# A change to a kernel

A Trainium2 kernel in raw Bass. Each change is traced through the code before it is run; then its result is given, and at the end why.

## The inputs

From the reference program:

~~~python
D_MODEL = 1024
BATCH = 1
SEQ = 256
DEPTH = 2
GRID_W = 64
CTX_LEN = 256
ATTN_HEADS = 4
ATTN_HEAD_DIM = 64
ATTN_V_DIM = 2 * ATTN_HEAD_DIM
ATTN_WIDTH = ATTN_HEADS * ATTN_V_DIM
CONV_WIDTH = D_MODEL // 4
CONV_K = 3
POOL_WIDTH = D_MODEL // 4
POOL_WINDOWS = (2, 4, 8, 16)
POOL_GROUPS = len(POOL_WINDOWS)
POOL_GROUP_DIM = POOL_WIDTH // POOL_GROUPS
MIX_WIDTH = ATTN_WIDTH + CONV_WIDTH + POOL_WIDTH
D_FF = 2816
ROPE_BASE = 10000.0
Q_BLOCK = 128
N_MOD = 9
EPS = 1e-6
COL_SIZES = (ATTN_WIDTH, ATTN_WIDTH, ATTN_WIDTH, CONV_WIDTH, CONV_WIDTH, CONV_WIDTH, POOL_WIDTH)
COL_SPLITS = tuple(int(v) for v in np.cumsum(COL_SIZES)[:-1])
IN_COLS = sum(COL_SIZES)
kernel_name = "hymba_diffattn_conv_pool_macaron_dit"
_drawn_inputs = setup_inputs
def setup_inputs(seed: int = 0) -> dict:
    key = jax.random.key(seed)
    ks = jax.random.split(key, 20)
    def n(k, shape, s):
        return jax.random.normal(k, shape, jnp.float32) * s
    return {
        "x": n(ks[0], (BATCH, SEQ, D_MODEL), 1.0),
        "c": n(ks[1], (BATCH, D_MODEL), 1.0),
        "ctx": n(ks[2], (BATCH, CTX_LEN, D_MODEL), 1.0),
        "c_ctx": n(ks[3], (D_MODEL,), 1.0),
        "norm_w": 1.0 + n(ks[4], (DEPTH, 3, D_MODEL), 0.1),
        "w_mod": n(ks[5], (DEPTH, D_MODEL, N_MOD * D_MODEL), 0.5 * D_MODEL ** -0.5),
        "b_mod": n(ks[6], (DEPTH, N_MOD * D_MODEL), 0.02),
        "ffn1_w_gu": n(ks[7], (DEPTH, D_MODEL, 2 * D_FF), D_MODEL ** -0.5),
        "ffn1_w_down": n(ks[8], (DEPTH, D_FF, D_MODEL), D_FF ** -0.5),
        "ffn2_w_gu": n(ks[9], (DEPTH, D_MODEL, 2 * D_FF), D_MODEL ** -0.5),
        "ffn2_w_down": n(ks[10], (DEPTH, D_FF, D_MODEL), D_FF ** -0.5),
        "w_in": n(ks[11], (DEPTH, D_MODEL, IN_COLS), D_MODEL ** -0.5),
        "w_out": n(ks[12], (DEPTH, MIX_WIDTH, D_MODEL), MIX_WIDTH ** -0.5),
        "q_norm_w": 1.0 + n(ks[13], (DEPTH, ATTN_HEAD_DIM), 0.1),
        "k_norm_w": 1.0 + n(ks[14], (DEPTH, ATTN_HEAD_DIM), 0.1),
        "lambda_qk": n(ks[15], (DEPTH, 4, ATTN_HEAD_DIM), 0.1),
        "subln_w": 1.0 + n(ks[16], (DEPTH, ATTN_V_DIM), 0.1),
        "conv_w": n(ks[17], (DEPTH, CONV_K, CONV_WIDTH), CONV_K ** -0.5),
        "pool_w": n(ks[18], (DEPTH, POOL_GROUPS, POOL_GROUP_DIM, POOL_GROUP_DIM), POOL_GROUP_DIM ** -0.5),
        "pool_scale": 1.0 + n(ks[19], (DEPTH, POOL_WIDTH), 0.1),
    }
def setup_inputs(seed=0):
    import zlib
    import numpy as np
    out = dict(_drawn_inputs(seed))
    spreads = {}
    factors = {'q_norm_w': 5.227, 'k_norm_w': 5.438, 'lambda_qk': 8.0, 'pool_scale': 3.214}
    for name, (base, spread) in spreads.items():
        noise = np.random.default_rng([zlib.crc32(name.encode()), seed]).standard_normal(out[name].shape)
        drawn = base * np.exp(spread * noise) if base else spread * noise
        out[name] = __import__('jax').numpy.asarray(drawn.astype(out[name].dtype))
    for name, factor in factors.items():
        out[name] = (out[name] * factor).astype(out[name].dtype)
    return out
~~~

## The kernel

This version passes the check below. Parts that the changes do not touch are left out, as marked.

~~~python
import math
from contextlib import ExitStack
import numpy as np
import concourse.bass as bass
from concourse import mybir
from concourse.alu_op_type import AluOpType as ALU
F32, F32R = mybir.dt.float32, mybir.dt.float32r
ACT = mybir.ActivationFunctionType
AX = mybir.AxisListType
P = 128
D = 1024
DC = D // P
S = 256
T = 2 * S
DEPTH = 2
F_FF = 2816
FC = F_FF // P
# ... lines 18 to 27 left out
RING = 5
SPL = 4
GU = 2 * FC
DN = FC
# ... lines 32 to 35 left out
OQ = CQ + CB
# ... lines 37 to 42 left out
NB = DEPTH * PER_LAYER
HN = D // 2
PAIRS = DC // 2
KQ = DC // 2
UNITS = DEPTH * N_MOD * 2
UC = HN // P * 2
# ... lines 49 to 51 left out
START_UNITS = 4
X_PARTS = 4
WARM = 9
SPARE_BANK = 2
EARLY_MODS = 2
ROWS_BANKS, TURN_BANKS = (5, 7), (6, 3)
# ... lines 58 to 72 stand in the diff
HALVES_DN = 5
DN_BANKS = ((0, 1, 2, 3), (4, 6, 7, 5))
FIRST = 3
FIRST_BANKS = ((0, 1, 2), (0, 1, 2), (5, 6, 7), (0, 1, 2), (0, 1, 2), (0, 1, 2))
STAT_BANK = (4, 3, 4, 3, 3, 4)
OUT_BANKS = ((4, 5, 6, 7), (0, 1, 2, 3))
# ... lines 79 to 82 left out
for _name, _n in (("c", DC * 2), ("norm_w", DEPTH * 3 * DC * 2), ("b_mod", DEPTH * N_MOD * DC * 2),
                  ("eps", 1), ("sel", 2), ("ones", P),
                  ("qw", DEPTH), ("kw", DEPTH), ("subln", DEPTH), ("conv", DEPTH * 2 * 3),
                  ("pscale", DEPTH * 2),
                  ("cos", S), ("sin", S), ("rcnt", 2 * S), ("halves", P),
                  ("ident", P), ("poolw", DEPTH * 2 * P)):
# ... lines 89 to 92 left out
NLAM = DEPTH * 4 * DH
def program(nc, wstream, wmod, cols, x_t, out):
    with ExitStack() as ctx:
        def sb(name, shape, dt=F32):
            return ctx.enter_context(nc.sbuf_tensor(name, shape, dt))
        def sem(name):
            return ctx.enter_context(nc.semaphore(name))
        cb = sb("cb", [P, 2, D])
        ring = ExitStack()
        raw = ring.enter_context(nc.sbuf_tensor("raw", [P, RING, BLK], F32))
        ring.close()
# ... lines 104 to 119 left out
        qh = heads.enter_context(nc.sbuf_tensor("qh", [P, 3, T], F32R))
        kh = heads.enter_context(nc.sbuf_tensor("kh", [P, 4, T], F32R))
        heads.close()
# ... lines 123 to 126 left out
        shared_b = sb("shared_b", [P, 4 * T])
        sil = shared_b[:, 0:2 * T].rearrange("p (a t) -> p a t", a=2)
        af = shared_b[:, 2 * T:4 * T].rearrange("p (a t) -> p a t", a=2)
        lnv = shared_b[:, 0:T]
        rstd = shared_b[:, T:2 * T]
        xt = shared_b[:, 2 * T:4 * T].rearrange("p (a t) -> p a t", a=4)
        rstd_last = shared_b[:, T + S:2 * T]
        gu_last = af[:, :, S:T]
        hidden = ExitStack()
        al = hidden.enter_context(nc.sbuf_tensor("al", [P, FC * T], F32R))
        ah = hidden.enter_context(nc.sbuf_tensor("ah", [P, FC * T], F32R))
        hidden.close()
        xh_last = al[:, 0:DC * T].rearrange("p (c t) -> p c t", c=DC)
        xl_last = al[:, DC * T:2 * DC * T].rearrange("p (c t) -> p c t", c=DC)
        hidden_last = ah[:, 0:2 * FC * S].rearrange("p (j v t) -> p j v t", j=FC, v=2)
        rounded = ExitStack()
        hid = rounded.enter_context(nc.sbuf_tensor("hid", [P, FC * T], F32))
        tlo = rounded.enter_context(nc.sbuf_tensor("tlo", [P, 4, KQ, 2, P], F32R))
        slo = rounded.enter_context(nc.sbuf_tensor("slo", [P, 3, KQ, P], F32R))
        thi = rounded.enter_context(nc.sbuf_tensor("thi", [P, 4, KQ, 2, P], F32R))
        shi = rounded.enter_context(nc.sbuf_tensor("shi", [P, 3, KQ, P], F32R))
        rounded.close()
        sums = ExitStack()
        sums.enter_context(nc.sbuf_tensor("sums_behind", [P, FC * T], F32))
# ... lines 151 to 160 stand in the diff
        wm0 = wm0_place.enter_context(nc.sbuf_tensor("wm0", [P, DC, 2, 2 * HN], F32))
        wm0_rows = wm0_place.enter_context(nc.sbuf_tensor("wm0_rows", [P, 2, EARLY_MODS * P], F32))
        lamk = wm0_place.enter_context(nc.sbuf_tensor("lamk", [P, NLAM], F32))
        lamt = wm0_place.enter_context(nc.sbuf_tensor("lamt", [P, 2, DH], F32))
        wm0_place.close()
        heads_low = ExitStack()
        kql = heads_low.enter_context(nc.sbuf_tensor("kql", [P, 8, T], F32R))
        heads_low.close()
        kq = sb("kq", [P, 8, T])
        vt = sb("vt", [P, 4, T])
        fifth = ExitStack()
        fifth.enter_context(nc.sbuf_tensor("five", [P, 5, T], F32))
        qh_last = fifth.enter_context(nc.sbuf_tensor("qh_last", [P, T], F32R))
        fifth.close()
        cx = sb("cx", [P, 8, T])
        out_squares = ExitStack()
        osq = out_squares.enter_context(nc.sbuf_tensor("osq", [P, 2, T], F32R))
        out_squares.close()
# ... lines 179 to 183 left out
        squares = ExitStack()
        sqh = squares.enter_context(nc.sbuf_tensor("sqh", [P, 2, T], F32R))
        sql = squares.enter_context(nc.sbuf_tensor("sql", [P, 2, T], F32R))
        squares.close()
# ... lines 188 to 202 left out
        ps = ctx.enter_context(nc.psum_tensor("ps", [P, 8, T], F32))
# ... lines 204 to 212 left out
        block_done = sem("block_done")
# ... lines 214 to 237 left out
        silu_done = sem("silu_done")
        mul_done = sem("mul_done")
# ... lines 240 to 293 left out
        x_sum = sem("x_sum")
        tsum_done = sem("tsum_done")
        thi_done = sem("thi_done")
        tlo_done = sem("tlo_done")
        wsum_done = sem("wsum_done")
# ... lines 299 to 309 stand in the diff
        def kq_high(b):
            return kh[:, b, :] if b < 4 else qh[:, b - 4, :] if b < 7 else qh_last[:, :]
        def width(m):
            return T if m < 5 else S
        def normed(d):
# ... lines 315 to 365 left out
        def idle_bank(p):
            return 6 + (p // 2 + 1) % 2
        def gu_bank(f, b):
            return FIRST_BANKS[3 * (f // 2) + 2 * (f % 2)][b] if b < FIRST else b % 4
        def seven(f, j):
# ... lines 371 to 376 stand in the diff
            return 2 * PAIRS * (u - START_UNITS)
        B_win = [PER_LAYER * l + FFN for l in range(DEPTH)]
        lam_init = [0.8 - 0.6 * math.exp(-0.3 * l) for l in range(DEPTH)]
        block = ctx.enter_context(nc.Block())
        @block.sync
        def _(sp):
# ... lines 383 to 405 left out
            for n in range(RING, NB):
                sp.wait_ge(block_done, n - RING + 1)
# ... lines 408 to 413 left out
        def _(pool):
# ... lines 415 to 433 left out
            def conv_pool_low(l):
                w = ntile(l)
                for k, c in enumerate(TAIL_CHUNKS[:4]):
# ... lines 437 to 439 left out
                    pool.tensor_tensor(xl[:, c, 0:w], cx[:, c, 0:w], xh32[:, c, 0:w], ALU.subtract)\
# ... lines 441 to 449 left out
        def _(act):
            x_sums = [0]
            def split(n):
                act.wait_ge(raw_in[n % RING], 16 * (n // RING + 1))
                if n >= SPL:
                    act.wait_ge(block_done, n - SPL + 1)
                act.activation(whi[:, n % SPL, :, :].rearrange("p a b -> p (a b)"), raw[:, n % RING, :], ACT.Copy)\
# ... lines 457 to 460 left out
            def silu(f, j, n0, w):
                act.wait_ge(block_done, n0 + 2 * j + 2)
                if FC * f + j >= 2:
                    act.wait_ge(mul_done, FC * f + j - 1)
                act.activation(sil[:, j % 2, 0:w], ps[:, gu_bank(f, 2 * j), 0:w], ACT.Silu).then_inc(silu_done, 1)
# ... lines 466 to 472 stand in the diff
            def x_sums_high():
                for k in range(4):
                    act.wait_ge(tsum_done, 4 * x_sums[0] + k + 1)
                    act.activation(thi[:, k, :, :, :], t32[:, k, :, :, :], ACT.Copy).then_inc(thi_done, 1)
                x_sums[0] += 1
            def weight_sums_high(f, j, n):
                k = seventh(f, j)
                split(n)
# ... lines 481 to 499 stand in the diff
                m = 3 * l + st
# ... lines 501 to 506 stand in the diff
                        act.wait_ge(cb_in, 16)
                        act.activation(cb[:, :, :], cb[:, :, :], ACT.Silu).then_inc(cb_done, 1)
                        act.wait_ge(cols2_in, 16)
                        act.activation(halves_r[:, :], col("halves", 0, P), ACT.Copy).then_inc(halves_in, 1)
                        act.activation(ones_r[:, :], col("ones", 0, P), ACT.Copy).then_inc(ones_in, 1)
                    if seven(f, j + 1):
                        weight_sums_high(f, j + 1, n + 2)
                    if j == 3:
                        x_sums_high()
                    for c in HALVES_AT[f].get(j, ()):
                        hidden_high(f, c)
                    if seven(f, j):
# ... lines 519 to 525 stand in the diff
                for b in range(HALF):
                    split_next(n0 + GU + b)
                    for c in range(HALVES_DN + 2 * b, min(HALVES_DN + 2 * b + 2, FC)):
                        hidden_high(f, c)
                for d in range(JOINT):
                    square(m + 1, d)
# ... lines 532 to 542 left out
            def ffn_last():
                f, w = 3, S
                F0 = FC * f
                n0 = PER_LAYER + FFN + MIX
                for j in range(FC):
# ... lines 548 to 555 left out
                    act.wait_ge(block_done, n0 + 2 * j + 2)
                    if j >= 2:
                        act.wait_ge(mul_done, F0 + j - 1)
# ... lines 559 to 561 left out
                    else:
                        act.activation(low_products(j), ps[:, b:b + 2, S:T], ACT.Copy).then_inc(srow_done, 1)
                    split_next(n0 + 2 * j + 1)
                    act.wait_ge(gu_scaled, j + 1)
                    act.wait_ge(mul_done, F0 + j - 1)
                    if 2 * j < WIDE_FROM:
                        act.wait_ge(srow_done, j + 1)
                        act.activation(sil[:, j % 2, 0:w], gu_last[:, 0, :], ACT.Silu, bias=srow[:, j % 2, 0, 0:1])\
                            .then_inc(silu_done, 1)
                    else:
                        act.activation(sil[:, j % 2, 0:w], gu_last[:, 0, :], ACT.Silu).then_inc(silu_done, 1)
# ... lines 573 to 619 left out
            def mixer(l):
# ... lines 621 to 635 left out
                def head_high(b):
                    act.wait_ge(qk_ready, 8 * l + b + 1)
                    act.activation(kq_high(b)[:, 0:wid(b)], kq[:, b, 0:wid(b)], ACT.Copy).then_inc(kq_hi, 1)
                for b in range(QKB):
                    split_next(n0 + b)
                    act.wait_ge(block_done, n0 + b + 1)
                    act.activation(kq[:, b, 0:wid(b)], ps[:, b % 4, 0:wid(b)], ACT.Copy).then_inc(evac, 1)
# ... lines 643 to 674 left out
                def conv_out(j):
                    act.wait_ge(block_done, n0 + CQ + j + 1)
                    act.activation(cx[:, C_SLOTS[j], 0:w], ps[:, 6 + j % 2, 0:w], ACT.Copy).then_inc(evac, 1)
# ... lines 678 to 706 left out
                def chunk_high(k):
                    c = TAIL_CHUNKS[k]
                    act.wait_ge(y_done, 4 * l + k + 1)
                    act.activation(xh[:, c, 0:w], cx[:, c, 0:w], ACT.Copy).then_inc(ch_done, 1)
                def tile_high(t):
                    act.wait_ge(os_done, TB[l] + t + 1)
                    act.activation(xh[:, 0:H, t * P:(t + 1) * P], of[:, t, :, :], ACT.Copy).then_inc(yh_done, 1)
# ... lines 714 to 723 left out
                act.wait_ge(block_done, n0 + CQ)
                for t in sorted(range(4), key=value_copied):
                    act.activation(vt[:, t, :], ps[:, 4 + t, :], ACT.Copy).then_inc(evac, 1)
# ... lines 727 to 765 left out
                else:
                    act.wait_ge(mod_col, UNITS)
                    act.activation(xh_last[:, :, S:XW], modc[:, N_MOD + 6, :, :], ACT.Copy).then_inc(shift_hi, 1)
# ... lines 769 to 778 left out
            act.activation(cs[:, :], col("c", 0, DC * 2), ACT.Silu).then_inc(cs_done, 1)
# ... lines 780 to 821 left out
        def _(dve):
# ... lines 823 to 836 left out
            def mod_pair(u, p, junk=products):
# ... lines 838 to 842 left out
                for v in range(2 if u < X_ONLY else 1):
                    at = u * UC + 2 * p + v
# ... lines 845 to 850 left out
            def mod_columns(u0, n):
                flat = modc[:, :, :, :].rearrange("p a b c -> p (a b c)")[:, u0 * UC:(u0 + n) * UC]
                dve.tensor_tensor(flat, flat, col("b_mod", u0 * UC, n * UC), ALU.add).then_inc(mod_col, n)
            def hidden(f, j, w):
                dve.wait_ge(silu_done, FC * f + j + 1)
                dve.tensor_tensor(hid[:, j * T:j * T + w], sil[:, j % 2, 0:w], ps[:, gu_bank(f, 2 * j + 1), 0:w],
                                  ALU.mult).then_inc(mul_done, 1)
            def hidden_low(f, j):
                dve.wait_ge(ah_done, FC * f + j + 1)
                if f < 3:
                    dst = slice(j * T, (j + 1) * T)
                    dve.tensor_tensor(al[:, dst], hid[:, dst], ah[:, dst].bitcast(F32), ALU.subtract).then_inc(al_done, 1)
                    return
                dve.tensor_tensor(hidden_last[:, j, 1, :], af[:, j % 2, 0:S], hidden_last[:, j, 0, :].bitcast(F32),
                                  ALU.subtract).then_inc(al_done, 1)
            def x_whole():
                for c in range(0, DC, 2):
                    dve.tensor_tensor(x32[:, c:c + 2, :, :, :].rearrange("p c s h t -> p (c s h t)"),
                                      xh32[:, c:c + 2, :].rearrange("p c t -> p (c t)"),
                                      xl[:, c:c + 2, :].bitcast(F32).rearrange("p c t -> p (c t)"), ALU.add)\
                        .then_inc(x_sum, 1)
            def x_sums(g):
                def quarter(c, h):
                    return x32[:, c:c + KQ, :, h, :].rearrange("p c s t -> p (c s) t")
                def token_sum(i):
                    return t32[:, i, :, :, :].rearrange("p c s t -> p (c s) t")
                b11, b12, b21, b22 = quarter(0, 0), quarter(0, 1), quarter(KQ, 0), quarter(KQ, 1)
                dve.wait_ge(x_sum, 4 * g + 4)
                dve.tensor_tensor(token_sum(0), b11, b12, ALU.subtract).then_inc(tsum_done, 1)
                dve.tensor_tensor(token_sum(1), b22, b12, ALU.subtract).then_inc(tsum_done, 1)
                dve.wait_ge(tsum_done, 4 * g + 1)
                dve.scalar_tensor_tensor(token_sum(2), token_sum(0), -1.0, b22, ALU.mult, ALU.subtract)\
                    .then_inc(tsum_done, 1)
                dve.wait_ge(tsum_done, 4 * g + 3)
                dve.scalar_tensor_tensor(token_sum(3), token_sum(2), -1.0, b21, ALU.mult, ALU.subtract)\
                    .then_inc(tsum_done, 1)
            def x_sums_low(g):
                for k in range(4):
                    dve.wait_ge(thi_done, 4 * g + k + 1)
                    dve.tensor_tensor(tlo[:, k, :, :, :], t32[:, k, :, :, :], thi[:, k, :, :, :].bitcast(F32),
                                      ALU.subtract).then_inc(tlo_done, 1)
            def weight_sums(f, j, n):
                k = seventh(f, j)
# ... lines 894 to 902 stand in the diff
                dve.tensor_tensor(s32[:, 1, :], s32[:, 0, :], gate[:, 0:h], ALU.add).then_inc(wsum_done, 1)
                dve.wait_ge(wsum_done, 4 * k + 3)
# ... lines 905 to 913 stand in the diff
                return a.rearrange("p (o t) -> p o t", o=1).broadcast_to([P, 2, S])
            def pair_of(a):
# ... lines 916 to 935 stand in the diff
            def seven_mul(f, j):
                k = seventh(f, j)
                dve.wait_ge(ups_done, k + 1)
                dve.wait_ge(silu_done, FC * f + j + 1)
                dve.scalar_tensor_tensor(hid[:, j * T:(j + 1) * T], ups, -1.0, sil[:, j % 2, :], ALU.mult, ALU.mult)                    .then_inc(mul_done, 1)
# ... lines 941 to 945 left out
            def update(m, d, bank, s=None):
                for v in range(streams(m + 1)) if s is None else (s,):
                    ins = dve.scalar_tensor_tensor(h[:, d, v * S:(v + 1) * S], ps[:, bank, v * S:(v + 1) * S],
                                                   gcol[:, m, d, v:v + 1], h[:, d, v * S:(v + 1) * S],
                                                   ALU.mult, ALU.add)
                ins.then_inc(h_done, 1)
            def update_wide(m, d, bank):
                own(dve.scalar_tensor_tensor(h[:, d, 0:S], ps[:, bank, S:2 * S], gcol[:, m, d, 0:1], h[:, d, 0:S],
                                             ALU.mult, ALU.add))
                dve.scalar_tensor_tensor(h[:, d, 0:S], ps[:, bank, 0:S], gcol[:, m, d, 0:1], h[:, d, 0:S],
                                         ALU.mult, ALU.add).then_inc(h_done, 1)
            def add_square(m, d, s=None):
# ... lines 958 to 964 left out
                else:
                    dve.wait_ge(ssq_done, add_count(m, d, q) - 1)
                    dve.tensor_tensor(ssq[:, a:b], ssq[:, a:b], sq[:, d % 2, a:b], ALU.add).then_inc(ssq_done, 1)
# ... lines 968 to 998 left out
            def part(m, d, s, n):
# ... lines 1000 to 1004 left out
                elif m == 1:
                    dve.wait_ge(block_done, n - TAIL + k + 1)
                else:
                    dve.wait_ge(block_done, n)
# ... lines 1009 to 1034 left out
            def ffn(l, st):
# ... lines 1036 to 1045 left out
                for j in range(FC):
                    n = n0 + 2 * j
                    if not seven(f, j + 2) and not seven(f, j + 1):
                        split_next(n)
                    if seven(f, j + 1):
                        if not seven(f, j - 1):
                            weight_sums(f, j + 1, n + 2)
                        dve.wait_ge(wsum_done, 4 * seventh(f, j + 1) + 4)
# ... lines 1054 to 1064 left out
                    mods(MODS_GU[f].get(j, 0))
                    if f == 0 and j == 1:
                        dve.wait_ge(lam_in, 16)
                        lambda_sums()
                    if seven(f, j):
                        seven_begin(f, j)
                        seven_end(f, j)
                        if seven(f, j + 2):
                            weight_sums(f, j + 2, n + 4)
# ... lines 1074 to 1080 stand in the diff
                nd = n0 + GU
                for b in range(HALF):
                    if b < HALF - 1:
                        split_next(nd + b)
                    for c in range(HALVES_DN + 2 * b, min(HALVES_DN + 2 * b + 2, FC)):
                        hidden_low(f, c)
                    mods(MODS_DN[f].get(b, 0), shared_b[:, 2 * T:4 * T])
# ... lines 1088 to 1092 left out
                dve.wait_ge(block_done, nd + HALF)
# ... lines 1094 to 1099 left out
                for b in range(HALF - TAIL):
                    split_next(nd + b)
                    mods(MODS_DN[f].get(HALF + b, 0), shared_b[:, 2 * T:4 * T])
# ... lines 1103 to 1108 left out
                dve.wait_ge(block_done, nd + HALF - TAIL)
# ... lines 1110 to 1112 left out
            def low_last(d):
                dve.wait_ge(ha_hi, d + 1)
                dve.scalar_tensor_tensor(xl_last[:, d, 0:S], h[:, d, 0:S], acol[:, 5, d, 0:1],
                                         xh_last[:, d, 0:S].bitcast(F32), ALU.mult, ALU.subtract).then_inc(ha_lo, 1)
            def ffn_last():
# ... lines 1118 to 1122 left out
                for j in range(FC):
# ... lines 1124 to 1135 left out
                    else:
                        dve.tensor_tensor(gu_last, ps[:, b:b + 2, 0:S], low_products(j), ALU.add).then_inc(gu_scaled, 1)
                    split_next(n0 + 2 * j + 1)
                    for d in normed_at(j):
                        dve.wait_ge(xn_hi, d + 1)
                        dve.scalar_tensor_tensor(xh[:, d, S:T], normed(d), modc[:, N_MOD + 6, d, 0:1],
                                                 xh[:, d, 0:S].bitcast(F32), ALU.add, ALU.subtract).then_inc(xn_lo, 1)
                    dve.wait_ge(gu_scaled, j + 1)
                    dve.wait_ge(silu_done, F0 + j + 1)
                    if 2 * j < WIDE_FROM:
                        dve.scalar_tensor_tensor(af[:, j % 2, 0:w], gu_last[:, 1, :], srow[:, j % 2, 1, 0:1],
                                                 sil[:, j % 2, 0:w], ALU.add, ALU.mult).then_inc(mul_done, 1)
                    else:
                        dve.tensor_tensor(af[:, j % 2, 0:w], gu_last[:, 1, :], sil[:, j % 2, 0:w], ALU.mult)\
                            .then_inc(mul_done, 1)
# ... lines 1151 to 1154 left out
                dve.wait_ge(block_done, nd + HALF)
# ... lines 1156 to 1160 left out
                for d in range(JOINT, DC):
                    if d < DC - 1:
                        dve.wait_ge(part_done, PART0[m] + d - JOINT + 1)
                    else:
                        dve.wait_ge(block_done, nd + HALF)
# ... lines 1166 to 1202 left out
            def pool_end(l, c):
                ns = ntile(l) // S
                u = cx[:, 6 + c, 0:ns * S].rearrange("p (s t) -> p s t", t=S)
                dve.tensor_tensor(u, cy[:, 0:ns, :], u, ALU.subtract).then_inc(pooled_done, 1)
# ... lines 1207 to 1214 left out
            def rope(l, b):
# ... lines 1216 to 1224 left out
                dve.tensor_tensor(kq[:, b, 0:S], kq[:, b, 0:S], rot[:, :], ALU.add).then_inc(qk_ready, 1)
            def head_low(l, b):
                wb = T if b < 4 else ntile(l)
                dve.wait_ge(kq_hi, 8 * l + b + 1)
                dve.tensor_tensor(kql[:, b, 0:wb], kq[:, b, 0:wb], kq_high(b)[:, 0:wb].bitcast(F32),
                                  ALU.subtract).then_inc(kq_lo, 1)
# ... lines 1231 to 1248 left out
            def mixer(l):
# ... lines 1250 to 1321 left out
                for p in range(1, STEPS):
# ... lines 1323 to 1340 left out
                    if l == 1 and p == 14:
                        dve.wait_ge(ch_done, 4 * l + 1)
                        dve.tensor_tensor(xl[:, TAIL_CHUNKS[0], 0:w], cx[:, TAIL_CHUNKS[0], 0:w],
                                          xh32[:, TAIL_CHUNKS[0], 0:w], ALU.subtract).then_inc(cl_first, 1)
# ... lines 1345 to 1376 left out
                if l == 0:
                    for d in range(JOINT):
                        split_next(n0 + OQ + d)
                        dve.wait_ge(block_done, n0 + OQ + d + 1)
# ... lines 1381 to 1387 left out
                dve.tensor_tensor(xl_last[:, :, S:XW], modc[:, N_MOD + 6, :, :], xh_last[:, :, S:XW].bitcast(F32),
                                  ALU.subtract).then_inc(shift_lo, 1)
                for d in range(DC):
                    dve.wait_ge(block_done, n0 + OQ + d + 1)
# ... lines 1392 to 1438 left out
        def _(pe):
# ... lines 1440 to 1443 left out
            def column_block(n, bank, a, b, last=True, middle=(DC, None, None)):
# ... lines 1445 to 1450 left out
                if last:
                    ins.then_inc(block_done, 1)
                return ins
            def first_blocks(m, n):
                for s in range(streams(m)):
                    a, b = s * S, (s + 1) * S
                    last = s == streams(m) - 1
                    for c in range(DC):
                        pe.wait_ge(xl_done, xstep(m, c, s))
                        for q in range(2):
# ... lines 1461 to 1465 left out
                            if last and c == DC - 1:
                                ins.then_inc(block_done, 1)
# ... lines 1468 to 1475 left out
            def ffn_last():
# ... lines 1477 to 1479 left out
                def first_part(q, chunks):
# ... lines 1481 to 1486 left out
                    if chunks[-1] == DC - 1:
                        ins.then_inc(block_done, 1)
# ... lines 1489 to 1495 left out
                for b in range(FIRST, GU):
# ... lines 1497 to 1503 left out
                    ins.then_inc(block_done, 1)
                def down(hf, b, order, parts=0):
                    n = n0 + GU + HALF * hf + b
                    banks = DN_BANKS[1 - hf]
# ... lines 1508 to 1520 left out
                    ins.then_inc(block_done, 1)
# ... lines 1522 to 1524 left out
                for b in range(HALF):
                    pe.wait_ge(al_done, FC * f + 2 * b + 2)
                    down(0, b, by_row)
                pe.wait_ge(gu_scaled, FC)
# ... lines 1529 to 1550 left out
            def start_chunk(q, d):
# ... lines 1552 to 1557 left out
                if d == DC - 1:
                    ins.then_inc(block_done, 1)
# ... lines 1560 to 1604 left out
            def seven_products(f, j, n):
                k = seventh(f, j)
                gate, up = (n % SPL, n % RING), ((n + 1) % SPL, (n + 1) % RING)
                def product(bank, at, weight, moving):
                    out = ps[:, bank, at:at + S].rearrange("p (s t) -> p s t", s=2)
                    for q in range(KQ):
                        hi_w, lo_w = weight(q)
                        hi_x, lo_x = moving(q)
                        ins = three(out, hi_w, lo_w, hi_x, lo_x, q == 0, q == KQ - 1)
                    return ins
# ... lines 1615 to 1636 stand in the diff
                pe.wait_ge(ssq_done, add_count(m, DC - 1, q))
                pe.matmul(ps[:, STAT_BANK[m], a:b], col("ones", 0, P), ssq[:, a:b], start=True, stop=True)\
                    .then_inc(stat_done, 1)
            def ffn(l, st):
                f = 2 * l + (st == 2)
                m = 3 * l + st
                n0 = PER_LAYER * l + (0 if st == 0 else FFN + MIX)
                w = width(m)
                F0 = FC * f
# ... lines 1646 to 1650 left out
                for j in range(2, FC):
                    pe.wait_ge(mul_done, F0 + j - 1)
                    if seven(f, j):
# ... lines 1654 to 1657 left out
                def down(hf, b, order, banks, a=0, z=w, first=0, final=HALF - 1, parts=0):
                    n = n0 + GU + HALF * hf + b
                    pe.wait_ge(lo_done, n + 1)
                    for r, d in order:
                        if hf == 0 and b == 0 and r == 0:
                            pe.wait_ge(mul_done, F0 + FC - (d < 2))
                        src = (2 * b + r) * T
                        ins = three(ps[:, banks[d], a:z], whi[:, n % SPL, 4 * r + d, :],
# ... lines 1666 to 1673 left out
                for b in range(HALF):
                    pe.wait_ge(al_done, F0 + 2 * b + 2)
                    down(0, b, pairs if b == 0 else by_row, DN_BANKS[0]).then_inc(block_done, 1)
                main = HALF - TAIL
                for b in range(main):
                    down(1, b, by_row, DN_BANKS[1], final=main - 1).then_inc(block_done, 1)
# ... lines 1680 to 1684 left out
                for b in range(main, HALF - 1):
                    down(1, b, by_row, DN_BANKS[1], S, T, first=main).then_inc(block_done, 1)
                    if b == main:
                        norm_stat(m + 1, 0)
                down(1, HALF - 1, by_bank, DN_BANKS[1], S, T, first=main, parts=3).then_inc(block_done, 1)
            def mixer(l):
# ... lines 1691 to 1719 left out
                def value_block(b):
# ... lines 1721 to 1729 left out
                    ins.then_inc(block_done, 1)
# ... lines 1731 to 1802 left out
                def half_block(p):
                    j, half = divmod(p, 2)
# ... lines 1805 to 1817 left out
                    if half == 1:
                        ins.then_inc(block_done, 1)
                    elif j == CB - 1:
                        ins.then_inc(x_free, 1)
                def out_part(d, chunks, a, b, start=False, stop=False, last=False):
# ... lines 1823 to 1827 left out
                    if last:
                        ins.then_inc(block_done, 1)
# ... lines 1830 to 1878 left out
                for s in range(2):
                    for d in range(JOINT, OB):
                        if s == 1:
                            pe.wait_ge(h_done, h_count(m, d - 4, 0))
                        half = column_block(n0 + OQ + d, OUT_BANKS[s][d % 4], s * S, (s + 1) * S, last=False)
                        half.then_inc(block_done if s else part_done, 1)
# ... lines 1885 to 1898 left out
def kernel(x, c, ctx, c_ctx, norm_w, w_mod, b_mod, ffn1_w_gu, ffn1_w_down, ffn2_w_gu, ffn2_w_down,
# ... lines 1900 to 1925 left out
    def two(a):
# ... lines 1927 to 1972 left out
~~~

## The check

Each version is built for the chip and then run in the instruction-level simulator with its race detector on. The run must end, and the outputs must be finite and agree with the reference within bounds. A version can fail by a data race, a semaphore race, a deadlock, NaN or inf, wrong values, a read of memory that it has not written, or a refusal by the build. The simulator fills memory that was never written with NaN and refuses most reads of bytes that still belong to an earlier tile.

## Change 1, to the kernel above

~~~diff
--- before.py
+++ after.py
@@ -58,15 +58,16 @@
 UNIT_AT = {0: (4, 12), 1: (16, 9), 2: (25, 11)}
 LATE_UNIT = 15
 X_ONLY = 28
-SEVENS = ((7, 11, 15, 19),
-          (4, 6, 8, 10, 12, 14, 16, 18, 20),
-          (4, 6, 8, 10, 12, 14, 16, 18, 20))
-MODS_GU = ({2: 1, 3: 1, 4: 2, 5: 2, 7: 2, 8: 2, 9: 2, 11: 2, 12: 2, 13: 2, 15: 2, 16: 2, 17: 2, 19: 2, 20: 2, 21: 1},
-           {1: 1, 5: 1, 7: 2, 9: 2, 10: 1, 11: 1, 12: 1, 13: 1, 14: 1, 15: 2, 17: 2, 19: 2, 20: 1},
-           {1: 1, 5: 1, 6: 1, 7: 2, 9: 2, 11: 2, 12: 1, 13: 2, 14: 2, 15: 2, 16: 2, 17: 2, 18: 2, 19: 2, 20: 2})
+SEVENS = ((7, 9, 11, 14, 17, 19),
+          (4, 5, 7, 8, 10, 11, 13, 14, 16, 18, 20),
+          (4, 5, 7, 8, 10, 11, 13, 14, 16, 18, 20))
+MODS_GU = ({2: 1, 3: 1, 4: 2, 5: 2, 6: 2, 8: 2, 9: 1, 10: 2, 11: 1, 12: 2, 13: 2, 14: 1, 15: 2, 16: 2, 18: 2, 19: 2, 20: 2},
+           {1: 1, 2: 1, 6: 2, 9: 2, 12: 2, 14: 1, 15: 2, 16: 1, 17: 2, 19: 2, 20: 2},
+           {1: 1, 2: 1, 6: 2, 9: 2, 11: 2, 12: 2, 13: 2, 14: 2, 15: 2, 16: 2, 17: 2, 18: 2, 19: 2, 20: 2})
 MODS_DN = ({0: 1, 1: 1, 2: 1, 3: 1, 4: 1, 5: 1, 6: 1, 7: 1, 8: 1, 9: 1, 10: 1, 11: 1, 12: 2, 13: 1, 14: 1, 15: 1, 16: 1, 17: 1},
            {0: 1, 1: 1, 2: 1, 3: 1, 4: 1, 5: 1, 6: 1, 7: 1, 8: 1, 9: 1, 10: 1, 11: 1, 12: 1, 13: 1, 14: 1, 15: 1, 16: 1, 17: 1},
            {0: 1, 1: 1, 2: 1, 3: 1, 4: 1, 5: 1, 6: 1, 7: 1, 8: 1, 9: 1, 10: 1, 11: 1, 12: 1, 13: 1, 14: 1, 15: 1, 16: 1, 17: 1})
+SECOND = ((), (5, 8, 11, 14), (5, 8, 11, 14))
 HALVES_AT = ({20: (0, 1), 21: (2, 3, 4)},
              {21: (0, 1, 2, 3, 4)},
              {21: (0, 1, 2, 3, 4)})
@@ -151,10 +152,20 @@
         t32 = sums.enter_context(nc.sbuf_tensor("t32", [P, 4, KQ, 2, P], F32))
         s32 = sums.enter_context(nc.sbuf_tensor("s32", [P, 3, KQ * P], F32))
         sums.close()
+        more = ExitStack()
+        more.enter_context(nc.sbuf_tensor("more_behind", [P, 16 * T], F32))
+        s32_more = more.enter_context(nc.sbuf_tensor("s32_more", [P, 3, KQ * P], F32))
+        shi_more = more.enter_context(nc.sbuf_tensor("shi_more", [P, 3, KQ, P], F32R))
+        more.close()
+        more_low = ExitStack()
+        more_low.enter_context(nc.sbuf_tensor("more_low_behind", [P, 16 * T], F32))
+        slo_more = more_low.enter_context(nc.sbuf_tensor("slo_more", [P, 3, KQ, P], F32R))
+        more_low.close()
+        s32s, shis, slos = (s32, s32_more), (shi, shi_more), (slo, slo_more)
         x32 = hid[:, 11 * T:19 * T].rearrange("p (c s h t) -> p c s h t", c=DC, s=2, h=2)
         xh_half = xh[:, :, :].rearrange("p c (s h t) -> p c s h t", s=2, h=2)
         xl_half = xl[:, :, :].rearrange("p c (s h t) -> p c s h t", s=2, h=2)
-        first_up = shared_b[:, 2 * T:3 * T]
+        firsts = shared_b[:, 2 * T:3 * T].rearrange("p (a t) -> p a t", a=2)
         two_ups = shared_b[:, 3 * T:4 * T]
         ups = ssq
         wm0_place = ExitStack()
@@ -299,11 +310,12 @@
         shi_done = sem("shi_done")
         slo_done = sem("slo_done")
         product1 = sem("product1")
-        products26 = sem("products26")
-        products75 = sem("products75")
-        products43 = sem("products43")
+        product6 = sem("product6")
+        product5 = sem("product5")
+        product3 = sem("product3")
         s1_done = sem("s1_done")
         gate_a = sem("gate_a")
+        silu_a = sem("silu_a")
         two_done = sem("two_done")
         ups_done = sem("ups_done")
         gate_b = sem("gate_b")
@@ -371,6 +383,14 @@
             return f < 3 and j in SEVENS[f]
         def seventh(f, j):
             return sum(len(SEVENS[i]) for i in range(f)) + SEVENS[f].index(j)
+        def sums_at(f, j):
+            return int(j in SECOND[f])
+        def seven_banks(f, j):
+            return (7, 2 * j % 4, 2 * j % 4 + 1) if sums_at(f, j) else (4, 5, 6)
+        def sums_used(f, j):
+            same = [seventh(g, i) for g in range(DEPTH + 1) for i in SEVENS[g]
+                    if (g, i) < (f, j) and sums_at(g, i) == sums_at(f, j)]
+            return max(same) + 1 if same else 0
         def sevens_until(f):
             return sum(len(SEVENS[i]) for i in range(f + 1))
         def unit_steps(u):
@@ -466,7 +486,7 @@
             def hidden_high(f, j):
                 act.wait_ge(mul_done, FC * f + j + 1)
                 if f < 3:
-                    act.wait_ge(products43, sevens_until(f))
+                    act.wait_ge(product3, sevens_until(f))
                     act.activation(ah[:, j * T:(j + 1) * T], hid[:, j * T:(j + 1) * T], ACT.Copy).then_inc(ah_done, 1)
                     return
                 act.activation(hidden_last[:, j, 0, :], af[:, j % 2, 0:S], ACT.Copy).then_inc(ah_done, 1)
@@ -481,19 +501,25 @@
                 act.wait_ge(wsum_done, 4 * k + 2)
                 split(n + 1)
                 act.wait_ge(wsum_done, 4 * k + 4)
-                act.activation(shi[:, :, :, :].rearrange("p k c n -> p (k c n)"),
-                               s32[:, :, :].rearrange("p k n -> p (k n)"), ACT.Copy).then_inc(shi_done, 1)
+                a = sums_at(f, j)
+                act.activation(shis[a][:, :, :, :].rearrange("p k c n -> p (k c n)"),
+                               s32s[a][:, :, :].rearrange("p k n -> p (k n)"), ACT.Copy).then_inc(shi_done, 1)
+            def first_copy(f, j):
+                k = seventh(f, j)
+                if k >= 2:
+                    act.wait_ge(two_done, k - 1)
+                act.wait_ge(product1, k + 1)
+                act.activation(firsts[:, k % 2, :], ps[:, seven_banks(f, j)[1], S:T], ACT.Copy).then_inc(s1_done, 1)
             def silu_seven(f, j):
                 k = seventh(f, j)
-                act.wait_ge(product1, k + 1)
                 act.wait_ge(mul_done, FC * f + j - 1)
-                act.activation(ups[:, 0:S], ps[:, 7, 0:S], ACT.Copy).then_inc(s1_done, 1)
                 halves = sil[:, j % 2, :].rearrange("p (s h t) -> p s h t", s=2, h=2)
-                gates = first_up.rearrange("p (h s t) -> p h s t", h=2, s=2)
                 act.wait_ge(gate_a, k + 1)
-                act.activation(halves[:, :, 0, :], gates[:, 0, :, :], ACT.Silu)
+                act.activation(halves[:, :, 0, :], ups[:, 0:S].rearrange("p (s t) -> p s t", s=2), ACT.Silu)\
+                    .then_inc(silu_a, 1)
                 act.wait_ge(gate_b, k + 1)
-                act.activation(halves[:, :, 1, :], gates[:, 1, :, :], ACT.Silu).then_inc(silu_done, 1)
+                act.activation(halves[:, :, 1, :], two_ups[:, S:T].rearrange("p (s t) -> p s t", s=2), ACT.Silu)\
+                    .then_inc(silu_done, 1)
             def ffn(l, st):
                 f = 2 * l + (st == 2)
                 n0 = PER_LAYER * l + (0 if st == 0 else FFN + MIX)
@@ -501,6 +527,8 @@
                 w = width(m)
                 for j in range(FC):
                     n = n0 + 2 * j
+                    if seven(f, j):
+                        first_copy(f, j)
                     if not seven(f, j + 2) and not seven(f, j + 1):
                         split_next(n)
                     if f == 0 and j == 1:
@@ -519,7 +547,7 @@
                         silu_seven(f, j)
                     else:
                         silu(f, j, n0, w)
-                    if seven(f, j + 1):
+                    if seven(f, j + 1) and not seven(f, j + 2):
                         split_next(n)
                     if not seven(f, j + 2):
                         split_next(n + 1)
@@ -894,9 +922,9 @@
                 gate, up = raw[:, n % RING, :], raw[:, (n + 1) % RING, :]
                 dve.wait_ge(raw_in[n % RING], 16 * (n // RING + 1))
                 dve.wait_ge(raw_in[(n + 1) % RING], 16 * ((n + 1) // RING + 1))
-                if k:
-                    dve.wait_ge(products43, k)
-                h = KQ * P
+                if sums_used(f, j):
+                    dve.wait_ge(product3, sums_used(f, j))
+                h, s32 = KQ * P, s32s[sums_at(f, j)]
                 dve.tensor_tensor(s32[:, 0, :], up[:, 0:h], up[:, h:2 * h], ALU.add).then_inc(wsum_done, 1)
                 dve.tensor_tensor(up[:, 0:h], up[:, 0:h], gate[:, 0:h], ALU.add).then_inc(wsum_done, 1)
                 dve.wait_ge(wsum_done, 4 * k + 1)
@@ -905,9 +933,10 @@
                 dve.tensor_tensor(s32[:, 2, :], s32[:, 1, :], gate[:, h:2 * h], ALU.add).then_inc(wsum_done, 1)
             def weight_sums_low(f, j):
                 dve.wait_ge(shi_done, seventh(f, j) + 1)
-                dve.tensor_tensor(slo[:, :, :, :].rearrange("p k c n -> p (k c n)"),
-                                  s32[:, :, :].rearrange("p k n -> p (k n)"),
-                                  shi[:, :, :, :].rearrange("p k c n -> p (k c n)").bitcast(F32), ALU.subtract)\
+                a = sums_at(f, j)
+                dve.tensor_tensor(slos[a][:, :, :, :].rearrange("p k c n -> p (k c n)"),
+                                  s32s[a][:, :, :].rearrange("p k n -> p (k n)"),
+                                  shis[a][:, :, :, :].rearrange("p k c n -> p (k c n)").bitcast(F32), ALU.subtract)\
                     .then_inc(slo_done, 1)
             banks = ps[:, :, :].rearrange("p b t -> p (b t)")
             def twice(a):
@@ -916,20 +945,24 @@
                 return a.rearrange("p (o t) -> p o t", o=2)
             def seven_begin(f, j):
                 k = seventh(f, j)
+                first, _, two = seven_banks(f, j)
                 dve.wait_ge(s1_done, k + 1)
-                dve.wait_ge(products26, k + 1)
-                dve.tensor_tensor(pair_of(first_up), twice(ups[:, 0:S]), pair_of(ps[:, 4, :]), ALU.add)\
+                dve.wait_ge(product6, k + 1)
+                dve.wait_ge(mul_done, FC * f + j)
+                dve.tensor_tensor(pair_of(ups), twice(firsts[:, k % 2, :]), pair_of(ps[:, first, :]), ALU.add)\
                     .then_inc(gate_a, 1)
                 dve.wait_ge(gate_a, k + 1)
-                dve.wait_ge(products75, k + 1)
-                dve.tensor_tensor(pair_of(two_ups), twice(first_up[:, S:T]), pair_of(ps[:, 6, :]), ALU.add)\
+                dve.wait_ge(product5, k + 1)
+                dve.tensor_tensor(pair_of(two_ups), twice(ups[:, S:T]), pair_of(ps[:, two, :]), ALU.add)\
                     .then_inc(two_done, 1)
             def seven_end(f, j):
                 k = seventh(f, j)
+                at = seven_banks(f, j)[1]
                 dve.wait_ge(two_done, k + 1)
-                dve.wait_ge(products43, k + 1)
-                last = banks[:, 5 * T:8 * T].rearrange("p (a t) -> p a t", a=2)[:, :, 0:S]
-                dve.tensor_tensor(first_up[:, S:T], two_ups[:, S:T], ps[:, 5, S:T], ALU.add).then_inc(gate_b, 1)
+                dve.wait_ge(product3, k + 1)
+                last = banks[:, at * T:(at + 3) * T].rearrange("p (a t) -> p a t", a=2)[:, :, 0:S]
+                dve.tensor_tensor(two_ups[:, S:T], two_ups[:, S:T], ps[:, at, S:T], ALU.add).then_inc(gate_b, 1)
+                dve.wait_ge(silu_a, k + 1)
                 dve.tensor_tensor(ups.rearrange("p (s h t) -> p h s t", s=2, h=2),
                                   twice(two_ups[:, 0:S]).rearrange("p h (s t) -> p h s t", s=2),
                                   last.rearrange("p h (s t) -> p h s t", s=2), ALU.add).then_inc(ups_done, 1)
@@ -1074,7 +1107,7 @@
                         seven_mul(f, j)
                     else:
                         hidden(f, j, w)
-                    if seven(f, j + 1):
+                    if seven(f, j + 1) and not seven(f, j + 2):
                         split_next(n)
                     if not seven(f, j + 2):
                         split_next(n + 1)
@@ -1615,22 +1648,25 @@
                 def in_block(slots, c):
                     return lambda q: (whi[:, slots[0], c + q, :], wlo[:, slots[1], c + q, :])
                 def of_sums(i):
-                    return lambda q: (shi[:, i, q, :], slo[:, i, q, :])
+                    return lambda q: (shis[a][:, i, q, :], slos[a][:, i, q, :])
                 def half(c, h):
                     return lambda q: (xh_half[:, c + q, :, h, :], xl_half[:, c + q, :, h, :])
                 def of_x(i):
                     return lambda q: (thi[:, i, q, :, :], tlo[:, i, q, :, :])
+                a = sums_at(f, j)
+                one, four, two = seven_banks(f, j)
                 pe.wait_ge(lo_done, n + 1)
-                product(7, 0, in_block(gate, 0), half(0, 0)).then_inc(product1, 1)
-                product(4, 0, in_block(gate, KQ), half(KQ, 0)).then_inc(block_done, 1)
+                product(four, S, in_block(gate, 0), half(0, 0)).then_inc(product1, 1)
+                product(one, 0, in_block(gate, KQ), half(KQ, 0)).then_inc(block_done, 1)
                 pe.wait_ge(lo_done, n + 2)
                 pe.wait_ge(tlo_done, 4 * f + 4)
-                product(5, 0, in_block(up, KQ), of_x(3))
-                product(6, 0, in_block(up, 0), of_x(1)).then_inc(block_done, 1)
+                product(four, 0, in_block(up, KQ), of_x(3))
+                product(two, 0, in_block(up, 0), of_x(1)).then_inc(block_done, 1)
                 pe.wait_ge(slo_done, k + 1)
-                product(4, S, of_sums(1), of_x(2)).then_inc(products26, 1)
-                product(6, S, of_sums(0), of_x(0)).then_inc(products75, 1)
-                product(5, S, of_sums(2), half(KQ, 1)).then_inc(products43, 1)
+                product(one, S, of_sums(1), of_x(2)).then_inc(product6, 1)
+                product(two, S, of_sums(0), of_x(0)).then_inc(product5, 1)
+                pe.wait_ge(s1_done, k + 1)
+                product(four, S, of_sums(2), half(KQ, 1)).then_inc(product3, 1)
             def norm_stat(m, s=None):
                 a, b = (0, width(m)) if s is None else (s * S, s * S + S)
                 q = s or 0
~~~

### Trace

1. The hunks in order:
   - Schedule tables: `SEVENS`, `MODS_GU`, new `SECOND`.
   - SBUF views `s32_more`, `shi_more`, `slo_more`; `first_up` becomes `firsts` (two slots).
   - Semaphores: three renamed (`product6`, `product5`, `product3`), `silu_a` added.
   - Helpers `sums_at`, `seven_banks`, `sums_used`.
   - ACT: `hidden_high` wait, selected `shis`/`s32s`, new `first_copy`, changed `silu_seven`, guarded `split_next(n)`.
   - DVE: `weight_sums` wait and buffers, `seven_begin`, `seven_end`, the same guard.
   - PE: bank choice, wait on `s1_done`.

2. Do the tables keep the modulation work whole? For f=0 the old counts sum to 29, and the new ones, 1+1+2+2+2+2+1+2+1+2+2+1+2+2+2+2+2, also give 29. For f=1 both give 18. For f=2 the old give 26 and the new give 2+12*2=26. No unit is lost.

3. Is each seven's `weight_sums` issued exactly once, in order of k? Take f=1.
   - j=3 issues 4 and j=4 issues 5 (3 is not a seven).
   - j=5 issues 7 through the `j + 2` branch, and j=6 skips because 5 is a seven.
   - j=7 issues 8, j=8 issues 10, j=10 issues 11, j=11 issues 13, j=13 issues 14, j=14 issues 16, j=16 issues 18, j=18 issues 20.
   - For f=0: j=6, 7, 9, 13, 16, 17 issue 7, 9, 11, 14, 17, 19.

   All are issued once and in rising order, so the thresholds `4 * k + ...` hold.

4. Does the guard omit or double a split? `split_next(n)` with `SPL=4` is consistent with block n+4, the gate of j+2. At j=3 both 4 and 5 are sevens, so the gate and up of 5 must come only from `weight_sums_high(f, 5, ...)` at j=4; the new guard suppresses the extra split. At j=4, 5 is a seven and 6 is not, so both splits run. At j=5, 7 is a seven and neither runs. Blocks stay in order.

5. Where do the new views lie, relative to `hid`? `hid` is 22T=11264 elements. `s32_more` covers 8192..9728 (16T..19T), `shi_more` 9728..11264 (19T..22T), and `slo_more` lies over `s32_more`, as `slo` lies over `s32`. No footprint is added past `hid`.
   - `x32` is 11T..19T, so it meets `s32_more`. The first second-set write is `weight_sums(f, 5)` at DVE j=4. ACT waits at j=3 in `x_sums_high` for `tsum_done`; the x sums feed that wait and precede on DVE. The exact call line of `x_sums` is left out.
   - `hid[16T:]` is first written by the hidden products at j=16. The last second-set seven is 14, and `seven_end(14)` waits `product3` before that.
   - f=0 has no second set, so `wm0` does not meet it.

   Each new tensor is written by DVE or ACT under its name before PE reads it, through `slo_done`.

6. Can a sums set be overwritten early? For j=7 in f=1, `sums_used` names seven 4; for j=8 it names seven 5. `product3` rises once per seven in PE order, so the threshold covers the last user of that set. For j=5 in f=1 it is 0: no earlier second user. Closed.

7. Are the banks free? j=4: 4,5,6. j=5: 7,2,3. j=6: 0,1. j=7: 4,5,6. j=8: 7,0,1. j=14: 7,0,1. PE waits `mul_done` F0+j-1, so j-2 is finished: j=3 has released 2,3 before j=5, and j=6 has released 0,1 before j=8. `last` for `at`=2 starts at bank 2 column 0 and at 2T+768, bank 3 column S, which is `two`'s upper half; with `at`=5 it is bank 5 and bank 6 upper. Both match the PE placement.

8. Do the sums still mean the same? `ups` becomes M1+M2 and M1+M6. `two_ups` becomes M1+M6+M7 and M1+M6+M5. Adding `ps[:, at, S:T]` (M3) gives the second gate half, and `last` supplies M4 and M5. Signs and operands match the old code.

9. Are the scratch buffers protected?
   - `firsts[k%2]` is rewritten at k only after `two_done` k-1, which follows the `gate_a` read of k-2.
   - ACT reads `ups[:, 0:S]`, and `seven_end` waits `silu_a` before overwriting it.
   - ACT reads `two_ups[:, S:T]`, and `seven_mul` waits `silu_done` before the next seven.
   - `mul_done` FC*f+j orders the previous `seven_mul` read of `ups`.

   Operands are F32 on SBUF and PSUM, with one PSUM input each.

10. Can the new waits cycle? PE seven 5 waits `s1_done`; ACT reaches `first_copy(5)` after `silu_seven(4)`, which needs `gate_b` of 4, hence PE's already issued products of 4. The block 5 splits and sums were made in iteration 4. The `first_copy(4)` ahead of `weight_sums_high(5)` needs `product1` of 4, whose low half was made at j=3, and `two_done` of an earlier seven. DVE waits `silu_a`, for which ACT waits on `mul_done` FC*f+j-1 and `gate_a`, both raised by DVE before that wait. No cycle.

11. Does PE disturb bank `four` while ACT copies its upper half? `product(four, S, ...)` raises `product1`; then PE writes `product(one, 0)` and `product(four, 0)`. Only the last product waits `s1_done`. So ACT's read of S:T can be unordered with PE's write of 0:S in the same bank. The bytes are disjoint, and the upper half is rewritten only after the wait. The start flag clears bits, not data, by the Trainium skill's PSUM page, and M1's group is complete. That page also warns that simultaneous accesses to one bank and quadrant collide even at disjoint columns, so this remains a real exposure.

12. How would the check treat that? Elsewhere PE runs `down(1, b, ..., S, T, first=main)` in `DN_BANKS[1]` and then `norm_stat(m + 1, 0)`, whose `ssq_done` requires stream-0 updates read from columns 0:S of those banks. No printed wait separates the first such write from these reads, so column-disjoint overlap appears in code that passes; the middle lines are left out. Timing helps too: all twelve matmuls of `product(one, 0)` lie between `product1` and the bank `four` write, though a late ACT would remove that gap.

13. The values, counts, buffers and waits close. The riskiest access is ACT's `first_copy` of bank `four` S:T. Its byte overwrite is closed by `pe.wait_ge(s1_done, k + 1)`; its bank-level overlap is not. The forecast is a pass, with a bank conflict as the main alternative.

Verdict before the run: it passes the check (chance of passing: 73 in 100).

### Result

The version failed with a data race.

~~~text
PsumBankConflict: PSUM bank conflict (core 0): Activation READ(ps) and the earlier PE WRITE(ps) both use PSUM bank 5, partitions 0-31, and nothing orders them: the earlier instruction is PE instruction #462 and engine Activation is only synchronized with PE instructions through #443.
Prior Instruction I-7927 :  PE Matmult out=[dt.float32@ps_set+2560:[[4096, 128], [1, 256]]] in=[dt.float32r@thi_set+3584:[[4096, 128], [1, 256]], dt.float32r@whi_set+3840:[[4096, 128], [1, 128]]] start_tensor_calc=False stop_tensor_calc=False tile_size=(128, 128) tile_position=(0, 0) 
Current Instruction I-974 : ACT Activation wait:S[product1]>=1 out=[dt.float32@shared_b_set+1024:[[2048, 128], [1, 256]]] in=[dt.float32@ps_set+2816:[[4096, 128], [1, 256]], 0, 1, 0] func=ActivationFunctionType.Copy  update:S[s1_done]++1
~~~

## Trying a fix

Step 11 found it. ACT I-974 reads `ps+2816`, bank 5's upper half, ordered only through PE #443, `product1`; PE #462 writes `ps+2560`, the lower half, in `product(four, 0, ...)`. `s1_done` must gate that earlier write, not only the last product.

~~~diff
--- before.py
+++ after.py
@@ -1661,4 +1661,5 @@
                 pe.wait_ge(lo_done, n + 2)
                 pe.wait_ge(tlo_done, 4 * f + 4)
+                pe.wait_ge(s1_done, k + 1)
                 product(four, 0, in_block(up, KQ), of_x(3))
                 product(two, 0, in_block(up, 0), of_x(1)).then_inc(block_done, 1)
@@ -1666,5 +1667,4 @@
                 product(one, S, of_sums(1), of_x(2)).then_inc(product6, 1)
                 product(two, S, of_sums(0), of_x(0)).then_inc(product5, 1)
-                pe.wait_ge(s1_done, k + 1)
                 product(four, S, of_sums(2), half(KQ, 1)).then_inc(product3, 1)
             def norm_stat(m, s=None):
~~~

After `product1`, PE writes only bank `one` until the copy completes, so both later products into `four` are ordered. The new risk is a cycle: the up block's `block_done` now needs `first_copy(j)`. That copy opens ACT iteration j, and the printed splits and silus before it need only earlier blocks or `product3` of earlier sevens. Left-out lines and a fault hidden behind this first conflict, perhaps in the second buffer set, remain the doubt. Chance of passing: 85 in 100.

The patched version passed the check.

The run confirms that waiting on `s1_done` before `product(four, 0, ...)` removes the conflict, and that the earlier wait closes no cycle; the patched version was not run on a chip. The patch cures the fault: the only lines moved are that wait. What it gives up is the overlap of ACT's copy with the products from `product(four, 0, ...)` to `product(two, S, ...)`, which now queue behind it.

## Why change 1 failed

The deciding rule is one of bank, not bytes: a read by one engine and a write by another in the same PSUM bank and partitions need an order between them, even at disjoint columns. The message states it, and so does the Trainium skill's PSUM page. Before the change the first product stood alone in bank 7, which no other product of the seven touched, so PE needed no `s1_done` wait between the products of one seven. The change put that product into the upper half of bank `four` and left the write of the lower half unordered with ACT's copy.

That page says that a TensorE write meeting a ScalarE read in one bank and quadrant raises an error even at disjoint columns, so a chip is exposed. Twelve matmuls stand between `product1` and PE's first write of the lower half of bank `four`; whether the two accesses meet on a chip was not run.

The trace in hindsight. Step 11 found the exact pair: ACT's read "can be unordered with PE's write of 0:S in the same bank". It also cited the skill's rule.

Step 12 then talked it away. It said "column-disjoint overlap appears in code that passes", from `down(1, b, ...)` and `norm_stat`. No unordered pair was shown there, only that no wait was printed, and that is not evidence that the checker allows one. Its second argument, the twelve matmuls in between, is timing. Timing orders nothing, because a late ACT still meets the write.

The printed code sufficed: PE has no `s1_done` wait between `product1` and `product(four, 0, ...)`, and ACT's copy reads the bank of that product, `seven_banks(f, j)[1]`.

Step 13 says that the waits close, which is false: it names the bank-level overlap as open itself and still forecasts a pass. The recounts in steps 2, 3 and 7 hold. The patched version passed with that one wait moved, so no second fault showed.

To carry over. When a change packs a product into the unused half of a PSUM bank, require that waits order another engine's access to one half and PE's writes to either half, wherever the two share a 32-partition quadrant. Neither disjoint columns nor intervening matmuls replace that order.
